# A change to a kernel

A Trainium2 kernel in raw Bass. Each change is traced through the code before it is run; then its result is given, and at the end why.

## The inputs

From the reference program:

~~~python
D_MODEL = 1024
BATCH = 1
SEQ = 512
DEPTH = 2
GRID_W = 64
CTX_LEN = 256
HEAD_DIM = 64
D_MIX = D_MODEL
W_SC = D_MIX // 4
W_CF = D_MIX // 4
W_GA = D_MIX // 4
W_WA = D_MIX - W_SC - W_CF - W_GA
N_HEADS_GA = W_GA // HEAD_DIM
N_KV_GA = N_HEADS_GA // 2
N_HEADS_WA = W_WA // HEAD_DIM
N_KV_WA = N_HEADS_WA // 2
SC_WIDTH = 3
CF_WIDTH = 31
WINDOW = 128
BLOCK = 128
ROPE_THETA = 10000.0
N_GROUPS = 4
N_PER_GROUP = 8
N_EXPERTS = N_GROUPS * N_PER_GROUP
TOP_K = 2
D_EXPERT = D_MODEL // 2
MOE_BLOCK = 128
NORM_EPS = 1e-6
NEG = -1e30
PROJ_SIZES = (W_SC, W_SC, W_SC, 2 * W_CF,
              W_GA, N_KV_GA * HEAD_DIM, N_KV_GA * HEAD_DIM,
              W_WA, N_KV_WA * HEAD_DIM, N_KV_WA * HEAD_DIM)
D_IN = sum(PROJ_SIZES)
kernel_name = 'hybrid_head_group_flow_block'
_drawn_inputs = setup_inputs
def setup_inputs(seed: int = 0) -> dict:
    key = jax.random.key(seed)
    ks = iter(jax.random.split(key, 27))
    L, D = DEPTH, D_MODEL
    def nrm(shape, scale):
        return jax.random.normal(next(ks), shape, jnp.float32) * scale
    def gain(shape):
        return 1.0 + nrm(shape, 0.05)
    return {
        'x': nrm((BATCH, SEQ, D), 1.0),
        'c': nrm((BATCH, D), 1.0),
        'ctx': nrm((BATCH, CTX_LEN, D), 1.0),
        'c_ctx': nrm((D,), 1.0),
        'mod_w': nrm((L, D, 6 * D), 0.5 * D ** -0.5),
        'mod_b': nrm((L, 6 * D), 0.02),
        'norm1_g': gain((L, D)),
        'norm2_g': gain((L, D)),
        'w_in': nrm((L, D, D_IN), D ** -0.5),
        'conv_a_w': nrm((L, SC_WIDTH, W_SC), SC_WIDTH ** -0.5),
        'conv_b_w': nrm((L, CF_WIDTH, W_CF), CF_WIDTH ** -0.5),
        'conv_b_b': nrm((L, W_CF), 0.02),
        'ln_b_g': gain((L, W_CF)),
        'ln_b_b': nrm((L, W_CF), 0.02),
        'qn_c_g': gain((L, HEAD_DIM)),
        'kn_c_g': gain((L, HEAD_DIM)),
        'qn_d_g': gain((L, HEAD_DIM)),
        'kn_d_g': gain((L, HEAD_DIM)),
        'sink_d': nrm((L, N_HEADS_WA), 0.5),
        'w_out': nrm((L, D_MIX, D), D_MIX ** -0.5),
        'rg_w': nrm((L, D, N_GROUPS), D ** -0.5),
        'rg_b': nrm((L, N_GROUPS), 0.01),
        're_w': nrm((L, D, N_EXPERTS), D ** -0.5),
        're_b': nrm((L, N_EXPERTS), 0.01),
        'e_gate': nrm((L, N_EXPERTS, D, D_EXPERT), D ** -0.5),
        'e_up': nrm((L, N_EXPERTS, D, D_EXPERT), D ** -0.5),
        'e_down': nrm((L, N_EXPERTS, D_EXPERT, D), D_EXPERT ** -0.5),
    }
def setup_inputs(seed=0):
    import zlib
    import numpy as np
    out = dict(_drawn_inputs(seed))
    spreads = {}
    factors = {'ctx': 2.824,
     'conv_b_b': 7.803,
     'ln_b_g': 5.269,
     'ln_b_b': 8.0,
     'qn_c_g': 8.0,
     'kn_c_g': 8.0,
     'qn_d_g': 8.0,
     'kn_d_g': 8.0,
     'sink_d': 8.0,
     'rg_b': 52.759,
     're_b': 6.211}
    for name, (base, spread) in spreads.items():
        noise = np.random.default_rng([zlib.crc32(name.encode()), seed]).standard_normal(out[name].shape)
        drawn = base * np.exp(spread * noise) if base else spread * noise
        out[name] = __import__('jax').numpy.asarray(drawn.astype(out[name].dtype))
    for name, factor in factors.items():
        out[name] = (out[name] * factor).astype(out[name].dtype)
    return out
~~~

## The kernel

This version passes the check below. Parts that the changes do not touch are left out, as marked.

~~~python
from contextlib import ExitStack
import concourse.bass as bass
from concourse import mybir
F32 = mybir.dt.float32
I32 = mybir.dt.int32
U32 = mybir.dt.uint32
ACT = mybir.ActivationFunctionType
ALU = mybir.AluOpType
AX = mybir.AxisListType
P = 128
D = 1024
KD = D // P
S = 512
C = 256
DEPTH = 2
XT, CT = S // P, C // P
NT = XT + CT
TOK = S + C
HD = 64
SCALE = HD ** -0.5
W_SC, W_CF, TAPS_A, TAPS_B = 256, 256, 3, 31
NG, NPG = 4, 8
NE = NG * NPG
DE = 512
B = 64
MAXB = NE + 2 * TOK // B
# ... lines 27 to 33 left out
for _name, _width in (("ident", P), ("ones", P), ("before", P), ("mask_prev", P), ("mask_next", P),
                      ("cos", XT * HD), ("sin", XT * HD), ("slot", 2 * B), ("limit", 2 * TOK // B // 2),
                      ("token", NT), ("slot_row", 1), ("half", 1), ("select", 2), ("eps", 1)):
# ... lines 37 to 40 left out
_at = 0
for _name, _width in (("norm1", KD), ("norm2", KD), ("mod_b", 6 * KD), ("conv_a", 2 * TAPS_A),
                      ("conv_b", 2 * TAPS_B), ("conv_bias", 2), ("ln_g", 2), ("ln_b", 2)):
    SMALL[_name] = (_at, _width)
    _at += _width
# ... lines 46 to 51 stand in the diff
def steps_before_attention(layer):
    conv = [("conv", ct) for ct in CONV_ORDER]
    qkv = [("qkv", u) for u in range(QKV_UNITS)]
    if layer:
        return conv + qkv
    mod = [("mod", n) for n in range(12 * DEPTH)]
    steps, mod = mod[:MOD_FIRST], mod[MOD_FIRST:]
    for n, step in enumerate(conv + qkv):
        beside = 2 if n == 9 else 0 if n in (14, 15, 21) else 1
        steps += [step, *mod[:beside]]
        mod = mod[beside:]
    return steps
MOD_FIRST = 4
MOD_CONV = MOD_FIRST + 11
def chunk_of(layer, step):
    kind, n = step
    if kind == "mod":
        return "mod", n // 12, n % 12 * 512, 512
    if kind == "conv":
        first = 768 if n >= 6 else 512 if n >= 4 else 0
        return "w_in", layer, first, 256 if first == 512 else 512
    return "w_in", layer, 1280 + n // NT * 512, 512
def chunks_before_experts(layer):
    chunks = []
    for step in steps_before_attention(layer):
        if chunk_of(layer, step) not in chunks:
            chunks.append(chunk_of(layer, step))
    return chunks + [("w_out", layer, c * 512, 512) for c in range(2)]
CHUNKS = [chunks_before_experts(layer) for layer in range(DEPTH)]
KINDS = ("gate", "up", "down")
HELD = 3
PIECES = [(kind, third) for third in range(HELD) for kind in KINDS]
# ... lines 84 to 93 stand in the diff
    return sum(EXPERTS_AT[third] for kind, third in PIECES if piece_slot(layer, kind, third) == slot)
def chunk_turn(layer, j):
    slot = chunk_slot(layer, j)
    before = sum(chunks_in(m, slot) + pieces_in(m, slot) for m in range(layer))
    return before + sum(chunk_slot(layer, i) == slot for i in range(j)) + 1
def piece_turn(layer, kind, third):
    slot = piece_slot(layer, kind, third)
    return sum(chunks_in(m, slot) + pieces_in(m, slot) for m in range(layer)) + chunks_in(layer, slot) + 1
def hybrid_flow_block(nc, x, ctx_tokens, conditions, consts, smalls, rows, w_mod, w_in, w_out, w_router,
                      e_gate, e_up, e_down, out):
    stack = ExitStack()
    with stack:
# ... lines 106 to 109 left out
        def sems(name):
            return [sem(f"{name}{layer}") for layer in range(DEPTH)]
        h2_dram = [nc.dram_tensor(f"h2_dram{l}", ((TOK, S)[l] * 2, D // 2), F32, kind="Internal").ap() for l in range(DEPTH)]
        y_dram = [nc.dram_tensor(f"y_dram{l}", ((2 * (TOK, S)[l] + B) * 2, D // 2), F32, kind="Internal").ap() for l in range(DEPTH)]
        ring = sb("ring", [P, SLOTS, SLOT])
        xres = sb("xres", [P, NT, D])
        r1 = sb("r1", [P, 6144])
        r2 = sb("r2", [P, 6144])
        r3 = sb("r3", [P, 6144])
# ... lines 119 to 129 left out
        qk_rstd = sb("qk_rstd", [P, 8])
        inverse = mod_row[:, 0:2 * P].rearrange("p (b n) -> p b n", b=2)
        inv_rows = mod_row[:, 2 * P:3 * P]
        stat = sb("stat", [P, 4, 4])
        nsink = sb("nsink", [P, DEPTH, 4])
        router_w = sb("router_w", [P, KD, NG + NE])
# ... lines 136 to 142 stand in the diff
        catT = r2[:, :].rearrange("p (k t) -> p k t", k=8)
        glu_w = 15 + S + 15 + C + 15
        glu = r2[:, 3072:3072 + 2 * glu_w].rearrange("p (i t) -> p i t", i=2)
# ... lines 146 to 151 stand in the diff
        xgT = r2[:, 4608:5120].rearrange("p (j h t) -> p j h t", j=4, h=2)
        silu = r2[:, 5120:5376]
        hid = r2[:, 5376:5632]
        hidT = r2[:, 5632:5888].rearrange("p (j h t) -> p j h t", j=2, h=2)
# ... lines 156 to 163 stand in the diff
        g1_b = r3[:, 0:2048].rearrange("p (j n) -> p j n", j=2)
        amp2_b = r3[:, 2048:4096].rearrange("p (j n) -> p j n", j=2)
        sh2_b = r3[:, 4096:6144].rearrange("p (j n) -> p j n", j=2)
        g2_b = r1[:, 4096:6144].rearrange("p (j n) -> p j n", j=2)
        y_pair = [v.rearrange("p (c n) -> p c n", c=2) for v in (
            r1[:, 0:2048], r1[:, 2048:4096], r2[:, 0:2048], r2[:, 2048:4096], r2[:, 4096:6144], r3[:, 4096:6144])]
        def part(first, *dims):
# ... lines 171 to 179 left out
        def cst(name):
            a, n = CONST[name]
            return const[:, a:a + n]
# ... lines 183 to 185 left out
        ident, ones = cst("ident"), cst("ones")
# ... lines 187 to 192 left out
        ps = stack.enter_context(nc.psum_tensor("ps", [P, 8, 512], F32))
        ps_flat = ps[:, :, :].rearrange("p b n -> p (b n)")
        consts_in = sem("consts_in")
        x_in = sem("x_in")
        slot_in = [sem(f"slot_in{s}_") for s in range(HELD * len(KINDS))]
# ... lines 198 to 200 left out
        mod_psum = sems("mod_psum")
        mod_rows, mod_turned, mod_ready = sem("mod_rows"), sem("mod_turned"), sem("mod_ready")
        xn_ready = sem("xn_ready")
        rms_std = sems("rms_std")
        h1_psum, h1_act, h1_vec = sem("h1_psum"), sem("h1_act"), sem("h1_vec")
        conv_psum, conv_act, conv_mul = sems("conv_psum"), sem("conv_act"), sem("conv_mul")
        pads_ready = sem("pads_ready")
        qkv_psum, qk_square, qk_sums, qk_stds = sem("qkv_psum"), sem("qk_square"), sem("qk_sums"), sem("qk_stds")
        qk_scaled, qk_ready, qkT_psum, qkT_ready = sem("qk_scaled"), sem("qk_ready"), sem("qkT_psum"), sem("qkT_ready")
        conv_done, ln_psum, ln_centred, ln_sq = sems("conv_done"), sem("ln_psum"), sem("ln_centred"), sem("ln_sq")
# ... lines 211 to 217 stand in the diff
        h2_ready, h2_stored = sems("h2_ready"), sems("h2_stored")
        h2T_psum, h2T_ready, logit_psum = sems("h2T_psum"), sems("h2T_ready"), sems("logit_psum")
        router_in = sem("router_in")
        route_exp, route_ask = sems("route_exp"), sems("route_ask")
        chosen, rank_psum, onehots, list_psum, route_done = (sems("chosen"), sems("rank_psum"), sems("onehots"),
                                                             sems("list_psum"), sems("route_done"))
        idx_copied, gathered, scattered = sems("idx_copied"), sems("gathered"), sems("scattered")
        gate_psum, up_psum, silu_ready, hid_ready = sems("gate_psum"), sems("up_psum"), sems("silu_ready"), sems("hid_ready")
        xgT_psum, xgT_ready, hidT_psum, hidT_ready = sems("xgT_psum"), sems("xgT_ready"), sems("hidT_psum"), sems("hidT_ready")
        hidT_second = sems("hidT_second")
        y_psum, y_ready = sems("y_psum"), sems("y_ready")
        y_loaded = [sem(f"y_loaded_tile{i}_") for i in range(NT)]
        y_scaled, y_weighted, x_done = sems("y_scaled"), sems("y_weighted"), sems("x_done")
        out_stored = sem("out_stored")
        xg_cleared = sem("xg_cleared")
        def tiles_of(layer):
# ... lines 234 to 243 stand in the diff
            return layer == 0 or i < XT
        LN_MEAN, LN_VAR = 7, 9
        TAPS_EARLY = 24
        CONV_ACT = {ct: n + 1 for n, ct in enumerate(CONV_ORDER[:8])}
        CONV_MUL = {4: 1, 5: 2}
        CONV_AT = {ct: n for n, ct in enumerate(CONV_ORDER)}
        VECTORS = [("g1", 16, g1_b), ("sh2", 24, sh2_b), ("amp2", None, amp2_b), ("g2", 40, g2_b)]
        def bc_list(layer):
            return [(n, m, dst, j) for n, m, dst in VECTORS for j, _, _ in streams_of(layer)]
# ... lines 253 to 271 left out
        def _(sp):
            sp.dma_start(const[:, :], consts).then_inc(consts_in, 16)
            sp.dma_start(small[:, :, :], smalls.rearrange("l p n -> p l n")).then_inc(consts_in, 16)
            sp.dma_start(cond[:, :, :], conditions).then_inc(consts_in, 16)
            for layer in range(DEPTH):
                sp.dma_start(row[:, layer, :], rows[layer].partition_broadcast(P)).then_inc(consts_in, 16)
            matrices = {"mod": w_mod, "w_in": w_in, "w_out": w_out}
            def used(layer, j):
                kind, m, a, _ = CHUNKS[layer][j]
                if kind == "mod":
                    return mod_psum[m], a // 512 + 1
                if kind == "w_in":
                    return {768: (conv_psum[m], 4), 0: (conv_psum[m], 8), 512: (conv_psum[m], 10),
                            1280: (qkv_psum, QKV_UNITS * m + NT), 1792: (qkv_psum, QKV_UNITS * m + 2 * NT)}[a]
                return out_psum[m], tiles_of(m) * (a // 512 + 1)
            def load_chunk(layer, j):
# ... lines 288 to 290 left out
                sp.dma_start(ring[:, slot, 0:KD * width], src).then_inc(slot_in[slot], 16)
            experts_of = {"gate": e_gate, "up": e_up, "down": e_down}
            def load_piece(layer, kind, third, e):
                src = experts_of[kind][layer, bass.ds(e, 1), :, :].rearrange("o p n -> p (o n)")
                slot = piece_slot(layer, kind, third)
                sp.dma_start(slot_ap(slot), src).then_inc(slot_in[slot], 16)
            def reload(layer, third, e):
                end = blocks_up_to(e - HELD)
                sp.wait_ge(gate_psum[layer], end)
                load_piece(layer, "gate", third, e)
                sp.wait_ge(up_psum[layer], end)
                load_piece(layer, "up", third, e)
                sp.wait_ge(y_psum[layer], end)
                load_piece(layer, "down", third, e)
            def blocks_up_to(e):
                return sp.value_load(blk_table[0:1, bass.ds(e + 1, 1)], min_val=1, max_val=MAXB)
# ... lines 307 to 314 stand in the diff
                            end = blocks_up_to(NE // HELD * HELD + third)
                        sp.wait_ge({"gate": gate_psum, "up": up_psum, "down": y_psum}[kind][layer - 1], end)
                        if j == 1:
                            for i in range(tiles_of(layer - 1)):
# ... lines 319 to 334 stand in the diff
                        reload(layer, third, HELD * turn + third)
                for third in range(NE % HELD):
                    reload(layer, third, NE // HELD * HELD + third)
        @block.tensor
        def _(pe):
            def wait_chunk(layer, j):
                pe.wait_ge(slot_in[chunk_slot(layer, j)], 16 * chunk_turn(layer, j))
            def mod_sums(n):
                wait_chunk(0, chunk_index(0, ("mod", n)))
                if n >= 2:
                    pe.wait_ge(mod_rows, n - 1 if n <= MOD_CONV else n)
                w = chunk_ap(0, chunk_index(0, ("mod", n)))
                for k in range(2):
                    for g in range(4):
                        mm = pe.matmul(ps[32 * g:32 * g + 32, mod_bank(n), :], cond[:, 2 * g + k, :], w[:, 2 * g + k, :],
                                       start=(k == 0), stop=(k == 1), tile_position=(0, 32 * g))
                mm.then_inc(mod_psum[n // 12], 1)
            def mod_turn(n):
                pe.wait_ge(mod_rows, n + 1)
                for t in range(4):
                    at = 8 * n + 2 * t
                    mm = pe.matmul(ps[:, turned_bank(n), at:at + 2], mod_row[:, t * P:(t + 1) * P], cst("select"),
                                   start=True, stop=True)
                mm.then_inc(mod_turned, 1)
            def h1_transposes(layer):
                for i in range(NT):
# ... lines 361 to 364 left out
                    for k in range(KD):
                        at = i % 2 * 1024 + k * P
                        mm = pe.transpose(ps_flat[:, at:at + P], xn[:, i, k * P:(k + 1) * P], ident)
                    mm.then_inc(h1_psum, 1)
            def conv_projection(layer, ct):
                _, _, first, _ = chunk_of(layer, ("conv", ct))
                n = chunk_index(layer, ("conv", ct))
                at = CONV_AT[ct]
# ... lines 373 to 377 left out
                if at >= 2:
                    pe.wait_ge(conv_act, 8 * layer + at - 1)
                w = chunk_ap(layer, n)
                col = ct * P - first
                for j, t0, tn in streams_of(layer):
                    for k in range(KD):
                        mm = pe.matmul(ps[:, (ct % 2) * 2 + j, 0:tn], w[:, k, col:col + P],
                                       h1T[:, t0 // P:(t0 + tn) // P, k, :], start=(k == 0), stop=(k == KD - 1))
                mm.then_inc(conv_psum[layer], 1)
# ... lines 387 to 400 stand in the diff
                if i == 0:
                    wait_chunk(layer, n)
                if u >= 2:
                    pe.wait_ge(qk_scaled, QKV_UNITS * layer + u - 1)
                elif layer == 0 and u == 1:
                    pe.wait_ge(mod_rows, MOD_CONV)
                c0 = 0 if is_full(layer, i) else 256
                for k in range(KD):
                    mm = pe.matmul(ps[:, 4 + u % 2, c0:512], h1T[:, i, k, :], chunk_ap(layer, n)[:, k, c0:512],
                                   start=(k == 0), stop=(k == KD - 1))
                mm.then_inc(qkv_psum, 1)
                if u >= 1:
                    qk_transposes(layer, u - 1)
            def ln_sums(layer, which):
# ... lines 415 to 419 left out
                    src = square
                for j, t0, tn in streams_of(layer):
                    for i in range(2):
                        mm = pe.matmul(ps[:, 2 + j, 0:tn], ones, src[:, i, t0:t0 + tn], start=(i == 0), stop=(i == 1))
# ... lines 424 to 473 stand in the diff
            def attention(layer):
                units = units_of(layer)
                pe.wait_ge(qkT_ready, QKV_UNITS * layer + NT)
                pe.wait_ge(ln_stds[layer], 1)
                scores(layer, 0, units[0])
                scores(layer, 1, units[1])
                qk_transposes(layer, QKV_UNITS - 1)
                pe.wait_ge(qkT_ready, QKV_UNITS * layer + QKV_UNITS)
# ... lines 482 to 491 left out
            def broadcast(layer, b):
                _, column, _, j = bc_list(layer)[b]
# ... lines 494 to 497 left out
                for k in range(KD):
                    value = amp[:, j, k:k + 1] if column is None else mod[:, layer, column + k, j:j + 1]
                    mm = pe.transpose(ps_flat[:, bc_bank(b) * 512 + k * P:bc_bank(b) * 512 + (k + 1) * P],
                                      value.to_broadcast([P, P]), ident)
                mm.then_inc(bc_psum[layer], 1)
            def h2_transposes(layer, i):
# ... lines 504 to 506 left out
                for k in range(KD):
                    mm = pe.transpose(ps_flat[:, 2048 + k * P:2048 + (k + 1) * P], h2_tok[:, i % 2, k * P:(k + 1) * P], ident)
                mm.then_inc(h2T_psum[layer], 1)
            def logits(layer, i):
# ... lines 511 to 513 left out
                for k in range(KD):
                    mm = pe.matmul(ps[:, 6, i * 36:(i + 1) * 36], h2T[:, i % 2, k, :], router_w[:, k, :],
                                   start=(k == 0), stop=(k == KD - 1))
                mm.then_inc(logit_psum[layer], 1)
            def out_projection(layer):
# ... lines 519 to 524 left out
                for u in range(2 * tiles):
# ... lines 526 to 533 left out
                    for k in range(8):
                        mm = pe.matmul(ps[:, u % 2, :], catT[:, k, i * P:(i + 1) * P], w[:, k, :],
# ... lines 536 to 553 left out
                pe.matmul(ps[:, 0, 0:tiles * NE], cst("before"), picked[:, 0:tiles, :], start=True, stop=False)
# ... lines 555 to 660 left out
        def _(ve):
            steps = [0]
            def own(ins):
                steps[0] += 1
                ins.then_inc(vec, 1)
# ... lines 666 to 715 left out
            def clear_pads(layer):
                for pads in ((cx, (0, 1 + S, 2 + S + C), 1), (glu, (0, 15 + S, 30 + S + C), 15)):
                    for at in pads[1]:
                        ins = nc.vector.memset(pads[0][:, :, at:at + pads[2]], 0.0)
                ins.then_inc(pads_ready, 1)
                ve.wait_ge(pads_ready, layer + 1)
            def conv_a_group(layer):
                w = sml(layer, "conv_a")
                for i in range(2):
                    ve.wait_ge(conv_act, 8 * layer + CONV_ACT[2 + i])
                    ve.wait_ge(conv_psum[layer], CONV_AT[4 + i] + 1)
                    for j, t0, tn in streams_of(layer):
                        at = t0 + 1 + j
                        ins = nc.vector.tensor_tensor(cx[:, i, at:at + tn], cx[:, i, at:at + tn],
# ... lines 730 to 747 left out
            def glu_product(layer):
                for i in range(2):
                    ve.wait_ge(conv_act, 8 * layer + CONV_ACT[8 + i])
                    for j, t0, tn in streams_of(layer):
                        at = t0 + 15 * (1 + j)
# ... lines 753 to 755 left out
            def conv_b_tap(layer, tap):
                w = sml(layer, "conv_b")
                ns = len(streams_of(layer))
                for i in range(2):
                    if tap:
                        settle(0 if tap == TAPS_B - 1 else ns)
                    for j, t0, tn in streams_of(layer):
# ... lines 763 to 769 left out
                        ins = nc.vector.scalar_tensor_tensor(out=dst, in0=src, scalar=wt, in1=dst,
                                                             op0=ALU.mult, op1=ALU.add)
                        if tap == TAPS_B - 1:
                            ins.then_inc(conv_done[layer], 1)
                        else:
                            own(ins)
            def rotate(layer, u):
                group, i = divmod(u, NT)
                full = is_full(layer, i)
                c0 = 0 if full else 256
                nh = 6 if full else 2
                h0 = 6 - nh
                gains = row[:, layer, group * 2 * HD:(group + 1) * 2 * HD]
                ve.wait_ge(qk_square, QKV_UNITS * layer + u + 1)
                nc.vector.tensor_reduce(qk_sum[:, h0:6], qk_tmp[:, c0:384].rearrange("p (h d) -> p h d", d=HD),
                                        AX.X, ALU.add).then_inc(qk_sums, 1)
                ve.wait_ge(qk_stds, QKV_UNITS * layer + u + 1)
                own(nc.vector.reciprocal(qk_rstd[:, h0:6], qk_std[:, h0:6]))
                settle()
                if u >= 1:
                    ve.wait_ge(qkT_psum, QKV_UNITS * layer + u)
                bank = ps[:, 4 + u % 2, c0:384].rearrange("p (h d) -> p h d", d=HD)
                heads = qk[:, c0:384].rearrange("p (h d) -> p h d", d=HD)
                if full:
                    own(nc.vector.tensor_tensor(qk[:, 0:256].rearrange("p (r kv d) -> p kv r d", r=2, kv=2),
# ... lines 795 to 806 stand in the diff
                                              gains[:, HD:2 * HD].unsqueeze(1).to_broadcast([P, 2, HD]), ALU.mult)
                if i >= XT:
                    ins.then_inc(qk_ready, 1)
                    return
                own(ins)
                settle()
                cos = cst("cos")[:, i * HD:(i + 1) * HD]
                sin = cst("sin")[:, i * HD:(i + 1) * HD]
                turned = qk_tmp.rearrange("p (h a b d) -> p h a b d", h=6, a=2, b=2)
                plain = qk.rearrange("p (h a b d) -> p h a b d", h=6, a=2, b=2)
                sins = sin.rearrange("p (a b d) -> p a b d", a=2, b=2)
                for b in range(2):
                    own(nc.vector.tensor_tensor(turned[:, :, :, b, :], plain[:, :, :, 1 - b, :],
                                                sins[:, :, b, :].unsqueeze(1).to_broadcast([P, 6, 2, 16]), ALU.mult))
# ... lines 821 to 834 stand in the diff
                    for j, t0, tn in streams_of(layer):
                        ins = nc.vector.scalar_tensor_tensor(out=catT[:, 2 + i, t0:t0 + tn], in0=ps[:, 2 + j, 0:tn],
                                                             scalar=-1.0 / W_CF, in1=catT[:, 2 + i, t0:t0 + tn],
                                                             op0=ALU.mult, op1=ALU.add)
                ins.then_inc(ln_centred, 1)
            def ln_scale(layer):
                n = S + (C if layer == 0 else 0)
                ve.wait_ge(ln_stds[layer], 1)
                own(nc.vector.reciprocal(ln_std[:, 0:n], ln_std[:, 0:n]))
                settle()
                for i in range(2):
                    nc.vector.tensor_tensor(catT[:, 2 + i, 0:n], catT[:, 2 + i, 0:n], ln_std[:, 0:n],
# ... lines 847 to 857 stand in the diff
                else:
                    h = 2 * kv + r
                    ins = nc.vector.tensor_scalar(stat[:, u % 4, 0:1], stat[:, u % 4, 3:4], -SCALE,
                                                  nsink[:, layer, h:h + 1], ALU.mult, ALU.min)
                ins.then_inc(neg_max[layer], 1)
            def unit_sum(layer, u, unit):
                _, group, _, _ = unit
                total = stat[:, u % 4, 1:2]
                if group == 1:
# ... lines 867 to 871 left out
                nc.vector.reciprocal(inverse[:, u // 2 % 2, u % 2 * HD:(u % 2 + 1) * HD],
                                     total.to_broadcast([P, HD])).then_inc(inv_ready[layer], 1)
            def pair_out(layer, pair, unit):
                i, group, kv, _ = unit
# ... lines 876 to 878 left out
                nc.vector.tensor_tensor(catT[:, 4 + 2 * group + kv, i * P:(i + 1) * P], ps[:, 6 + pair % 2, 0:P],
                                        inv_rows[:, :], ALU.mult).then_inc(o_ready[layer], 1)
# ... lines 881 to 891 left out
            def residual(layer, u):
# ... lines 893 to 901 left out
                nc.vector.tensor_tensor(scratch[:, u % 2, :], ps[:, u % 2, :], g1_b[:, j, cols], ALU.mult).then_inc(out_read[layer], 1)
                ve.wait_ge(out_read[layer], u + 1)
                nc.vector.tensor_tensor(xres[:, i, cols], xres[:, i, cols], scratch[:, u % 2, :], ALU.add).then_inc(x_mid[layer], 1)
            def norm2(layer, i):
# ... lines 906 to 917 left out
                nc.vector.tensor_tensor(h2_tok[:, i % 2, :], h2_tok[:, i % 2, :], sh2_b[:, j, :],
                                        ALU.add).then_inc(h2_ready[layer], 1)
            def route(layer):
# ... lines 921 to 930 left out
                index = part(1038, NT)[:, 0:t]
# ... lines 932 to 1125 left out
        def _(ac):
            steps = [0]
            def own(ins):
                steps[0] += 1
                ins.then_inc(act_step, 1)
# ... lines 1131 to 1145 left out
            def modulate(layer, i):
# ... lines 1147 to 1150 left out
                for k in range(KD // 2):
                    at = i % 2 * 1024 + k * P
                    ins = nc.scalar.activation(h1T[:, i, k, :], ps_flat[:, at:at + P], ACT.Identity,
# ... lines 1154 to 1167 left out
            def mod_sums(n):
# ... lines 1169 to 1171 left out
                nc.scalar.copy(mod_row[:, :], ps[:, mod_bank(n), :]).then_inc(mod_rows, 1)
            def conv_copies(layer, tiles):
                for ct in tiles:
# ... lines 1175 to 1178 left out
                    for j, t0, tn in streams_of(layer):
                        src = ps[:, i * 2 + j, 0:tn]
                        if ct < 2:
                            ins = nc.scalar.copy(catT[:, i, t0:t0 + tn], src)
                        elif ct < 4:
                            ins = nc.scalar.copy(cx[:, i, t0 + 1 + j:t0 + 1 + j + tn], src)
                        elif ct < 8:
                            ins = nc.scalar.copy(glu[:, i, t0 + 15 * (1 + j):t0 + 15 * (1 + j) + tn], src)
                        else:
                            ins = nc.scalar.activation(catT[:, 2 + i, t0:t0 + tn], src, ACT.Sigmoid)
                    ins.then_inc(conv_act, 1)
            def qkv_copies(layer, u):
                group, i = divmod(u, NT)
                full = is_full(layer, i)
                c0 = 0 if full else 256
                h0 = 0 if full else 4
                ac.wait_ge(qkv_psum, QKV_UNITS * layer + u + 1)
# ... lines 1196 to 1198 left out
                if u >= 1:
                    ac.wait_ge(qk_ready, QKV_UNITS * layer + u)
                nc.scalar.activation(qk_tmp[:, c0:384], ps[:, 4 + u % 2, c0:384], ACT.Square).then_inc(qk_square, 1)
                ac.wait_ge(qk_sums, QKV_UNITS * layer + u + 1)
                nc.scalar.activation(qk_std[:, h0:6], qk_sum[:, h0:6], ACT.Sqrt, bias=eps,
                                     scale=1.0 / HD).then_inc(qk_stds, 1)
# ... lines 1205 to 1209 left out
            def ln_roots(layer):
                n = S + (C if layer == 0 else 0)
                ac.wait_ge(ln_psum, 2 * layer + 2)
                nc.scalar.activation(ln_std[:, 0:n], ps_flat[:, 1024:1024 + n], ACT.Sqrt, bias=eps,
                                     scale=1.0 / W_CF).then_inc(ln_stds[layer], 1)
            def ln_silu(layer):
                n = S + (C if layer == 0 else 0)
                for i in range(2):
                    ac.wait_ge(ln_centred, 3 * layer + i + 2)
                    nc.scalar.activation(catT[:, 2 + i, 0:n], catT[:, 2 + i, 0:n], ACT.Silu,
                                         bias=sml(layer, "ln_b")[:, i:i + 1],
# ... lines 1221 to 1235 stand in the diff
                    h = 2 * kv + r
                    nc.scalar.activation(stat[:, u % 4, 2:3], row[:, layer, 4 * HD + h:4 * HD + h + 1], ACT.Exp,
# ... lines 1238 to 1261 stand in the diff
                    if u + 2 < len(units):
                        for v in (u + 2, u + 3):
                            unit_exp(layer, v, units[v])
            def store_broadcasts(layer, first, end):
                for b in range(first, end):
                    _, _, dst, j = bc_list(layer)[b]
                    ac.wait_ge(bc_psum[layer], b + 1)
                    at = bc_bank(b) * 512
                    if dst is g2_b:
                        ac.wait_ge(logit_psum[layer], tiles_of(layer))
                    nc.scalar.copy(dst[:, j, :], ps_flat[:, at:at + 1024]).then_inc(bc_ready[layer], 1)
# ... lines 1273 to 1281 left out
            def store_h2T(layer, i):
# ... lines 1283 to 1285 left out
                nc.scalar.copy(h2T[:, i % 2, :, :].rearrange("p k t -> p (k t)"), ps_flat[:, 2048:3072]).then_inc(h2T_ready[layer], 1)
            def experts(layer):
                ac.wait_ge(route_done[layer], 1)
                blocks = ac.value_load(blk_table[0:1, NE:NE + 1], min_val=1, max_val=MAXB)
                nc.scalar.copy(silu[:, 0:1], ssq[:, 0:1]).then_inc(y_ready[layer], 1)
# ... lines 1291 to 1297 left out
                def rows_out():
                    nc.scalar.copy(y_rows, ps[:, 3, :]).then_inc(y_ready[layer], 1)
# ... lines 1300 to 1317 left out
            for layer in range(DEPTH):
# ... lines 1319 to 1348 left out
                nc.scalar.activation(part(1092, NT, NG + 1)[:, 0:tiles, :], part(1062, NT, NG + 1)[:, 0:tiles, :],
                                     ACT.Exp).then_inc(route_exp[layer], 1)
# ... lines 1351 to 1355 left out
        def _(po):
            count = po.alloc_register("count")
            count_in = po.alloc_register("count_in")
            po.dma_start(xres[:, 0:XT, :], x.rearrange("o (i p) n -> p (o i) n", p=P)).then_inc(x_in, 16)
            po.dma_start(xres[:, XT:NT, :], ctx_tokens.rearrange("o (i p) n -> p (o i) n", p=P)).then_inc(x_in, 16)
            for layer in range(DEPTH):
                tiles = tiles_of(layer)
# ... lines 1363 to 1372 stand in the diff
                    po.wait_ge(h2_stored[layer], 16 * (i + 1))
                po.wait_ge(route_done[layer], 1)
                blocks = po.value_load(blk_table[0:1, NE:NE + 1], min_val=1, max_val=MAXB)
                def gather(q):
# ... lines 1377 to 1421 left out
                rows = 4 * tiles * P
# ... lines 1423 to 1425 left out
                for i in range(tiles):
                    po.wait_ge(y_weighted[layer], i + 1)
                    nc.gpsimd.tensor_tensor(xres[:, i, :], xres[:, i, :], y_pair[i][:, 0, :], ALU.add).then_inc(x_done[layer], 1)
# ... lines 1429 to 1431 left out
            po.wait_ge(out_stored, 16 * XT)
def shape_constants():
# ... lines 1434 to 1445 left out
    half = HD // 2
# ... lines 1447 to 1449 left out
    ac = (token % GRID_W).astype(np.float32)[:, None] * inv
# ... lines 1451 to 1463 left out
def kernel(**inputs):
# ... lines 1465 to 1479 left out
    smalls, rows = [], []
    for layer in range(DEPTH):
# ... lines 1482 to 1503 left out
    args = [nc.dram_tensor(k, v.shape, _mybir.dt.from_np(v.dtype), kind="ExternalInput").ap() for k, v in arrays.items()]
    for i, (shape, dtype) in enumerate(_OUTS):
        args.append(nc.dram_tensor(f"out_{i}_dram", shape, _mybir.dt.from_np(_np.dtype(dtype)), kind="ExternalOutput").ap())
# ... lines 1507 to 1510 left out
~~~

## The check

Each version is built for the chip and then run in the instruction-level simulator with its race detector on. The run must end, and the outputs must be finite and agree with the reference within bounds. A version can fail by a data race, a semaphore race, a deadlock, NaN or inf, wrong values, a read of memory that it has not written, or a refusal by the build. The simulator fills memory that was never written with NaN and refuses most reads of bytes that still belong to an earlier tile.

## Change 1, to the kernel above

~~~diff
--- before.py
+++ after.py
@@ -46,6 +46,7 @@
 N_SMALL = _at
 N_ROW = 4 * HD + 4 + NG + NE
 SLOTS = 6
+ROTATING = 5
 SLOT = 4096
 QKV_UNITS = 2 * NT
 CONV_ORDER = (6, 7, 8, 9, 0, 1, 2, 3, 4, 5)
@@ -84,10 +85,10 @@
 EXPERTS_AT = [len(range(third, NE, HELD)) for third in range(HELD)]
 TURN = [0, len(CHUNKS[0])]
 def chunk_slot(layer, j):
-    return (TURN[layer] + j) % SLOTS
+    return (TURN[layer] + j) % ROTATING
 def piece_slot(layer, kind, third):
     n = PIECES.index((kind, third))
-    return (TURN[layer] + len(CHUNKS[layer]) + n) % SLOTS if n < SLOTS else n
+    return (TURN[layer] + len(CHUNKS[layer]) + n) % ROTATING if n < ROTATING else n
 def chunks_in(layer, slot):
     return sum(chunk_slot(layer, j) == slot for j in range(len(CHUNKS[layer])))
 def pieces_in(layer, slot):
@@ -136,7 +137,6 @@
         h1T = r1[:, :].rearrange("p (i k t) -> p i k t", i=NT, k=KD)
         prob = r1[:, 0:1536].rearrange("p (b n) -> p b n", b=2)
         probT = r1[:, 1536:3072].rearrange("p (b n) -> p b n", b=2)
-        kT_pad = r1[:, 3072:6144].rearrange("p (g kv t) -> p g kv t", g=2, kv=2)
         h2T = r1[:, 0:2048].rearrange("p (b k t) -> p b k t", b=2, k=KD)
         h2_tok = r1[:, 2048:4096].rearrange("p (b n) -> p b n", b=2)
         scratch = r1[:, 4096:5120].rearrange("p (b n) -> p b n", b=2)
@@ -146,6 +146,7 @@
         square = r2[:, 3072:3072 + 1536].rearrange("p (i t) -> p i t", i=2)
         qk = r2[:, 4704:5088]
         qk_tmp = r2[:, 5088:5472]
+        q_twice = r2[:, 5472:5984]
         ln_std = r2[:, 3072:3072 + TOK]
         late_slots = [r2[:, 0:SLOT], r1[:, 0:SLOT], r3[:, 0:SLOT]]
         xg = r2[:, 4096:4608]
@@ -156,8 +157,8 @@
         y_rows = r3[:, 4608:5120]
         xn = r3[:, :].rearrange("p (i n) -> p i n", i=NT)
         v_tok = r3[:, 0:1536].rearrange("p (i n) -> p i n", i=NT)
-        qT = r3[:, 1536:4608].rearrange("p (i t) -> p i t", i=4)
-        kT = r3[:, 4608:6144].rearrange("p (i t) -> p i t", i=2)
+        qT = [v.rearrange("p (h t) -> p h t", h=4) for v in (r3[:, 1536:4608], ring[:, SLOTS - 1, 0:3072])]
+        kT = r3[:, 4608:6144].rearrange("p (g s t) -> p g s t", g=2, s=2)
         cx_w = 1 + S + 1 + C + 1
         cx = r3[:, 1536:1536 + 2 * cx_w].rearrange("p (i t) -> p i t", i=2)
         conv_a = r3[:, 4608:6144].rearrange("p (i t) -> p i t", i=2)
@@ -211,7 +212,6 @@
         ln_stds, ln_done = sems("ln_stds"), sems("ln_done")
         s_psum, neg_max, exp_done, sink_exp = sems("s_psum"), sems("neg_max"), sems("exp_done"), sems("sink_exp")
         pT_psum, pT_ready, o_psum, o_ready = sems("pT_psum"), sems("pT_ready"), sems("o_psum"), sems("o_ready")
-        keys_zeroed, keys_padded = sems("keys_zeroed"), sems("keys_padded")
         inv_ready = sems("inv_ready")
         amp_ready, bc_psum, bc_ready = sems("amp_ready"), sems("bc_psum"), sems("bc_ready")
         out_psum, out_read, x_mid = sems("out_psum"), sems("out_read"), sems("x_mid")
@@ -234,10 +234,18 @@
             return NT if layer == 0 else XT
         def streams_of(layer):
             return [(0, 0, S), (1, S, C)][:2 if layer == 0 else 1]
-        def key_tiles(layer, group, i):
-            if i >= XT:
-                return 0, 0
-            return (0, XT) if group == 0 else (max(i - 1, 0), min(i + 2, XT))
+        KEY_ORDER = ((0, 4, 2), (1, 5, 3))
+        def key_tiles(group, i):
+            near = range(XT) if group == 0 else range(max(i - 1, 0), min(i + 2, XT))
+            seen = [*(near if i < XT else ()), *range(XT, NT)]
+            return [[t for t in order if t in seen] for order in KEY_ORDER]
+        def key_span(group, i):
+            even, odd = key_tiles(group, i)
+            return 512 - len(even) * P, 512 + len(odd) * P
+        def key_columns(group, i):
+            lo, _ = key_span(group, i)
+            even, odd = key_tiles(group, i)
+            return [(t, lo + n * P) for n, t in enumerate(even + odd)]
         def units_of(layer):
             return [(i, g, kv, r) for i in range(tiles_of(layer)) for g in range(2) for kv in range(2) for r in range(2)]
         def is_full(layer, i):
@@ -307,8 +315,8 @@
             for layer in range(DEPTH):
                 n_chunks = len(CHUNKS[layer])
                 for j in range(n_chunks):
-                    if j >= SLOTS:
-                        sp.wait_ge(*used(layer, j - SLOTS))
+                    if j >= ROTATING:
+                        sp.wait_ge(*used(layer, j - ROTATING))
                     elif layer:
                         kind, third = PIECES[j]
                         if kind == "gate":
@@ -319,16 +327,19 @@
                                 sp.wait_ge(y_loaded[i], 16 * layer)
                     load_chunk(layer, j)
                 tiles = tiles_of(layer)
-                for n, (kind, third) in enumerate(PIECES):
-                    if n < SLOTS:
-                        sp.wait_ge(*used(layer, n_chunks + n - SLOTS))
-                    elif n == SLOTS:
+                for n in (0, 1, 2, 5, 3, 4, 6, 7, 8):
+                    if n < ROTATING:
+                        sp.wait_ge(*used(layer, n_chunks + n - ROTATING))
+                    elif n == 5:
+                        sp.wait_ge(s_psum[layer], len(units_of(layer)))
+                    elif n == 6:
                         sp.wait_ge(out_psum[layer], 2 * tiles)
-                    elif n == SLOTS + 1:
+                    elif n == 7:
                         sp.wait_ge(logit_psum[layer], tiles)
                         sp.wait_ge(h2_stored[layer], 16 * tiles)
                     else:
                         sp.wait_ge(route_done[layer], 1)
+                    kind, third = PIECES[n]
                     load_piece(layer, kind, third, third)
                 with sp.Fori(1, NE // HELD) as turn:
                     for third in range(HELD):
@@ -387,14 +398,14 @@
             def qk_transposes(layer, u):
                 i = u % NT
                 pe.wait_ge(qk_ready, QKV_UNITS * layer + u + 1)
-                if u >= 2:
-                    pe.wait_ge(qkT_ready, QKV_UNITS * layer + u - 1)
+                if u >= 1:
+                    pe.wait_ge(qkT_ready, QKV_UNITS * layer + u)
                 elif layer == 0:
                     pe.wait_ge(mod_rows, MOD_CONV)
                     pe.wait_ge(mod_ready, 3)
-                for r in range(2 if is_full(layer, i) else 0):
-                    pe.transpose(ps[:, 6 + u % 2, r * P:(r + 1) * P], qk[:, r * P:(r + 1) * P], ident)
-                pe.transpose(ps[:, 6 + u % 2, 2 * P:3 * P], qk[:, 256:384], ident).then_inc(qkT_psum, 1)
+                for h in range(4 if is_full(layer, i) else 0):
+                    pe.transpose(ps[:, 6, h * P:(h + 1) * P], q_twice[:, h * P:(h + 1) * P], ident)
+                pe.transpose(ps[:, 7, 0:P], qk[:, 256:384], ident).then_inc(qkT_psum, 1)
             def qkv_projection(layer, u):
                 i = u % NT
                 n = chunk_index(layer, ("qkv", u))
@@ -424,50 +435,44 @@
                 mm.then_inc(ln_psum, 1)
             def scores(layer, u, unit):
                 i, group, kv, r = unit
-                a, b = key_tiles(layer, group, i)
-                w = (b - a) * P
-                q = qT[:, group * 2 + r, i * P:(i + 1) * P]
+                lo, _ = key_span(group, i)
                 bank = (u % 2) * 2
                 if u >= 2:
                     pe.wait_ge(exp_done[layer], u - 1)
-                if u == 0 or u == 4:
-                    pe.wait_ge(keys_padded[layer], 2 * (group + 1))
-                if w:
-                    masks = []
-                    if group == 1 and i > 0:
-                        masks.append((512 - w, cst("mask_prev")))
-                    if group == 1 and i < XT - 1:
-                        masks.append((512 - P, cst("mask_next")))
-                    pe.matmul(ps[:, bank, 512 - w:512], q, kT_pad[:, group, kv, a * P:b * P], start=True, stop=not masks)
-                    for m, (at, mask) in enumerate(masks):
-                        pe.matmul(ps[:, bank, at:at + P], ident, mask, start=False, stop=m == len(masks) - 1)
-                pe.matmul(ps[:, bank + 1, 0:C], q, kT_pad[:, group, kv, S:TOK], start=True, stop=True).then_inc(s_psum[layer], 1)
+                masks = []
+                for t, at in key_columns(group, i):
+                    if group == 1 and t < XT and abs(t - i) == 1:
+                        masks.append((at, cst("mask_prev" if t < i else "mask_next")))
+                for half, (tiles, order) in enumerate(zip(key_tiles(group, i), KEY_ORDER)):
+                    rows = slice((kv ^ half) * HD, (kv ^ half) * HD + HD)
+                    first, n = order.index(tiles[0]) * P, len(tiles) * P
+                    at = lo if half == 0 else 0
+                    mm = pe.matmul(ps[:, bank + half, at:at + n], qT[group][rows, r * 2 + kv, i * P:(i + 1) * P],
+                                   kT[rows, group, half, first:first + n], start=True,
+                                   stop=not masks or half != (i + 1) % 2, tile_position=(rows.start, 0))
+                for m, (at, mask) in enumerate(masks):
+                    mm = pe.matmul(ps_flat[:, bank * 512 + at:bank * 512 + at + P], ident, mask,
+                                   start=False, stop=m == len(masks) - 1)
+                mm.then_inc(s_psum[layer], 1)
             def attend(layer, u, unit, last_pT):
                 i, group, kv, r = unit
-                a, b = key_tiles(layer, group, i)
-                tiles = list(range(a, b)) + list(range(XT, NT))
-                w = (b - a) * P
                 pe.wait_ge(exp_done[layer], u + 1)
                 if last_pT:
                     pe.wait_ge(*last_pT)
-                for n in range(len(tiles)):
-                    at = 512 - w + n * P
-                    mm = pe.transpose(ps_flat[:, 2048 + at:2048 + at + P], prob[:, u % 2, at:at + P], ident)
+                for _, at in key_columns(group, i):
+                    mm = pe.transpose(ps_flat[:, 2048 + at:2048 + at + P], prob[:, u % 2, at - P:at], ident)
                 mm.then_inc(pT_psum[layer], 1)
             def weigh(layer, pair, unit):
                 i, group, kv, _ = unit
-                a, b = key_tiles(layer, group, i)
-                tiles = list(range(a, b)) + list(range(XT, NT))
-                w = (b - a) * P
+                columns = key_columns(group, i)
                 pe.wait_ge(pT_ready[layer], 2 * pair + 2)
                 if pair >= 2:
                     pe.wait_ge(o_ready[layer], pair - 1)
-                for n, t in enumerate(tiles):
-                    at = 512 - w + n * P
+                for n, (t, at) in enumerate(columns):
                     for r in range(2):
                         mm = pe.matmul(ps[r * HD:(r + 1) * HD, 6 + pair % 2, 0:P],
                                        v_tok[:, t, group * P + kv * HD:group * P + (kv + 1) * HD],
-                                       probT[:, r, at:at + P], start=(n == 0), stop=(n == len(tiles) - 1),
+                                       probT[:, r, at - P:at], start=(n == 0), stop=(n == len(columns) - 1),
                                        tile_position=(0, r * HD))
                 pe.wait_ge(inv_ready[layer], 2 * pair + 2)
                 pe.transpose(ps[:, 6 + pair % 2, P:2 * P], inverse[:, pair % 2, :], ident).then_inc(o_psum[layer], 1)
@@ -795,12 +800,19 @@
                                                 bank[:, 0:4, :].rearrange("p (kv r) d -> p kv r d", kv=2),
                                                 qk_rstd[:, 0:4].rearrange("p (kv r) -> p kv r", kv=2).unsqueeze(3)
                                                 .to_broadcast([P, 2, 2, HD]), ALU.mult))
-                nc.vector.tensor_tensor(heads[:, nh - 2:nh, :], bank[:, nh - 2:nh, :],
-                                        qk_rstd[:, 4:6].unsqueeze(2).to_broadcast([P, 2, HD]),
-                                        ALU.mult).then_inc(qk_scaled, 1)
+                for kv in range(2):
+                    ins = nc.vector.tensor_scalar(heads[:, nh - 2 + (kv ^ i % 2), :], bank[:, nh - 2 + kv, :],
+                                                  qk_rstd[:, 4 + kv:5 + kv], None, ALU.mult)
+                ins.then_inc(qk_scaled, 1)
                 settle()
                 ve.wait_ge(qk_scaled, QKV_UNITS * layer + u + 1)
-                if full:
+                both = q_twice.rearrange("p (h c d) -> p h c d", h=4, c=2)
+                def twice(v):
+                    return v.rearrange("p (h d) -> p h d", h=4).unsqueeze(2).to_broadcast([P, 4, 2, HD])
+                if full and i >= XT:
+                    own(nc.vector.tensor_tensor(both, twice(qk[:, 0:256]),
+                                                gains[:, 0:HD].unsqueeze(1).unsqueeze(1).to_broadcast([P, 4, 2, HD]), ALU.mult))
+                elif full:
                     own(nc.vector.tensor_tensor(heads[:, 0:4, :], heads[:, 0:4, :],
                                                 gains[:, 0:HD].unsqueeze(1).to_broadcast([P, 4, HD]), ALU.mult))
                 ins = nc.vector.tensor_tensor(heads[:, nh - 2:nh, :], heads[:, nh - 2:nh, :],
@@ -821,14 +833,16 @@
                 settle()
                 own(nc.vector.tensor_tensor(heads, heads, cos.unsqueeze(1).to_broadcast([P, 6, HD]), ALU.mult))
                 settle()
-                nc.vector.tensor_tensor(qk[:, :], qk[:, :], qk_tmp[:, :], ALU.add).then_inc(qk_ready, 1)
+                own(nc.vector.tensor_tensor(both, twice(qk[:, 0:256]), twice(qk_tmp[:, 0:256]), ALU.add))
+                nc.vector.tensor_tensor(qk[:, 256:384], qk[:, 256:384], qk_tmp[:, 256:384], ALU.add).then_inc(qk_ready, 1)
             def store_qk(layer, u):
                 group, i = divmod(u, NT)
                 ve.wait_ge(qkT_psum, QKV_UNITS * layer + u + 1)
-                bank = ps[:, 6 + u % 2, 0:384].rearrange("p (r t) -> p r t", r=3)
                 if is_full(layer, i):
-                    own(nc.vector.tensor_copy(qT[:, group * 2:group * 2 + 2, i * P:(i + 1) * P], bank[:, 0:2, :]))
-                nc.vector.tensor_copy(kT[:, group, i * P:(i + 1) * P], bank[:, 2, :]).then_inc(qkT_ready, 1)
+                    own(nc.vector.tensor_copy(qT[group][:, :, i * P:(i + 1) * P],
+                                              ps[:, 6, :].rearrange("p (h t) -> p h t", h=4)))
+                first = KEY_ORDER[i % 2].index(i) * P
+                nc.vector.tensor_copy(kT[:, group, i % 2, first:first + P], ps[:, 7, 0:P]).then_inc(qkT_ready, 1)
             def ln_centre(layer):
                 ve.wait_ge(ln_psum, 2 * layer + 1)
                 for i in range(2):
@@ -847,11 +861,10 @@
                                             ALU.mult).then_inc(ln_centred, 1)
             def unit_max(layer, u, unit):
                 i, group, kv, r = unit
-                a, b = key_tiles(layer, group, i)
-                w = (b - a) * P
+                lo, hi = key_span(group, i)
                 base = (u % 2) * 1024
                 ve.wait_ge(s_psum[layer], u + 1)
-                own(nc.vector.tensor_reduce(stat[:, u % 4, 3:4], ps_flat[:, base + 512 - w:base + TOK], AX.X, ALU.max))
+                own(nc.vector.tensor_reduce(stat[:, u % 4, 3:4], ps_flat[:, base + lo:base + hi], AX.X, ALU.max))
                 settle()
                 if group == 0:
                     ins = nc.vector.tensor_scalar(stat[:, u % 4, 0:1], stat[:, u % 4, 3:4], -SCALE, None, ALU.mult)
@@ -1221,15 +1234,14 @@
                                          scale=sml(layer, "ln_g")[:, i:i + 1]).then_inc(ln_done[layer], 1)
             def unit_exp(layer, u, unit):
                 i, group, kv, r = unit
-                a, b = key_tiles(layer, group, i)
-                w = (b - a) * P
+                lo, hi = key_span(group, i)
                 base = (u % 2) * 1024
                 ac.wait_ge(neg_max[layer], u + 1)
                 if u >= 2:
                     ac.wait_ge(pT_psum[layer], u - 1)
                 if u >= 4:
                     ac.wait_ge(inv_ready[layer], u - 3)
-                nc.scalar.activation(prob[:, u % 2, 512 - w:TOK], ps_flat[:, base + 512 - w:base + TOK], ACT.Exp,
+                nc.scalar.activation(prob[:, u % 2, lo - P:hi - P], ps_flat[:, base + lo:base + hi], ACT.Exp,
                                      bias=stat[:, u % 4, 0:1], scale=SCALE,
                                      accum_out=stat[:, u % 4, 1:2]).then_inc(exp_done[layer], 1)
                 if group == 1:
@@ -1238,24 +1250,15 @@
                                          bias=stat[:, u % 4, 0:1]).then_inc(sink_exp[layer], 1)
             def unit_pT(layer, u, unit):
                 i, group, _, _ = unit
-                a, b = key_tiles(layer, group, i)
-                w = (b - a) * P
+                lo, hi = key_span(group, i)
                 ac.wait_ge(pT_psum[layer], u + 1)
                 if u >= 2:
                     ac.wait_ge(o_psum[layer], u // 2)
-                nc.scalar.copy(probT[:, u % 2, 512 - w:TOK], ps_flat[:, 2048 + 512 - w:2048 + TOK]).then_inc(pT_ready[layer], 1)
-            def pad_keys(layer, group):
-                ac.wait_ge(qkT_ready, QKV_UNITS * layer + NT * (group + 1))
-                ac.wait_ge(qkv_psum, QKV_UNITS * layer + QKV_UNITS)
-                ac.wait_ge(keys_zeroed[layer], 4)
-                for half, kv in ((slice(0, HD), 0), (slice(HD, P), 1)):
-                    nc.scalar.copy(kT_pad[half, group, kv, :], kT[half, group, :]).then_inc(keys_padded[layer], 1)
+                nc.scalar.copy(probT[:, u % 2, lo - P:hi - P], ps_flat[:, 2048 + lo:2048 + hi]).then_inc(pT_ready[layer], 1)
             def attention(layer):
                 units = units_of(layer)
-                pad_keys(layer, 0)
                 unit_exp(layer, 0, units[0])
                 unit_exp(layer, 1, units[1])
-                pad_keys(layer, 1)
                 for u in range(0, len(units), 2):
                     for v in (u, u + 1):
                         unit_pT(layer, v, units[v])
@@ -1363,10 +1366,6 @@
                 if layer:
                     po.wait_ge(logit_psum[layer - 1], tiles_of(layer - 1))
                 po.dma_start(router_w[:, :, :], w_router[layer].rearrange("(k p) n -> p k n", p=P)).then_inc(router_in, 16)
-                po.wait_ge(qkv_psum, QKV_UNITS * layer + QKV_UNITS)
-                for group in range(2):
-                    nc.gpsimd.memset(kT_pad[HD:P, group, 0, :], 0.0).then_inc(keys_zeroed[layer], 1)
-                    nc.gpsimd.memset(kT_pad[0:HD, group, 1, :], 0.0).then_inc(keys_zeroed[layer], 1)
                 for i in range(tiles):
                     po.wait_ge(h2_ready[layer], i + 1)
                     po.dma_start(h2_dram[layer].rearrange("(t h) n -> t (h n)", h=2)[i * P:(i + 1) * P, :], h2_tok[:, i % 2, :]).then_inc(h2_stored[layer], 16)
~~~

### Trace

1. The hunks, in order.
- `ROTATING = 5`: chunks and pieces 0-4 rotate over ring slots 0-4; pieces 5-8 use `slot_in[n]`.
- `kT_pad` is removed; `q_twice = r2[:, 5472:5984]` is new.
- `qT` becomes two views: `r3[:, 1536:4608]` and `ring[:, 5, 0:3072]`. `kT` is `[g, s, 384]`.
- `keys_zeroed` and `keys_padded` are removed.
- `KEY_ORDER`, `key_span` and `key_columns` are new; `key_tiles` is rewritten.
- SP: chunk waits use `ROTATING`, the pieces are reordered, piece 5 waits on `s_psum`.
- `qk_transposes`: four q heads into bank 6, keys into bank 7, wait `qkT_ready >= 12*layer+u`.
- `scores`: two 64-row matmuls on different row tiles into `bank` and `bank+1`, then masks.
- `attend`, `weigh`, `unit_max`, `unit_exp`, `unit_pT`: new columns, shifted by `P` in SBUF.
- `rotate`: key heads swapped on odd tiles, `q_twice` written. `store_qk` follows.
- `pad_keys` and the Pool memsets go.

2. Slots. There are 24 mod chunks, 5 `w_in` chunks and 2 `w_out` chunks, so layer 0 has at most 31 and layer 1 has 7. Are all 24 mod steps emitted? After the first 4, the 22 steps add 1 each, n=9 adds 2, and 14, 15, 21 add 0: 18+2 = 20. The total is 31. Layer 0 piece n<5 takes slot (31+n)%5 = 1,2,3,4,0 and waits on `used(31+n-5)`, chunks 26..30, slots 1,2,3,4,0. Layer 1 chunk j takes (31+j)%5, the slot of `PIECES[j]` of layer 0, which is the piece the `elif layer` branch waits on. Layer 1 pieces take (38+n)%5 = 3,4,0,1,2, against chunks 2..6 in slots 3,4,0,1,2. All three lists agree.

3. Can the shorter ring deadlock? Chunks are listed in order of first use, and chunk j needs chunk j-5 finished. The long-lived chunk is `w_in` 1280, used over six units (steps 10-15). Mods follow steps 10, 11, 12, 13, and none follow 14 and 15. So four chunks come between, and the fifth, 1792, waits for `qkv_psum >= 6`, reached at step 15 before step 16 needs it. Chunk 1792 has mods after steps 16-20, five chunks. The fifth, after step 20, is j+5 from 1792 and waits `used` = `qkv_psum >= 12`, which comes from step 21, unit 11.

4. That needs a recount. Mods left after the first 4: 20. Steps 0-8 take 9, step 9 takes 2 (11 = `MOD_CONV - MOD_FIRST`), steps 10-13 take 4 (15), steps 16-20 take 5 (20). The last is mod 23, placed after step 20 and before step 21. The chunk list from there: 1792 at index a, then mods 19, 20, 21, 22, 23 at a+1..a+5. Counting back from the end, `w_out` is 29 and 30, mod 23 is 28, mod 19 is 24, and 1792 is 23. Chunk 28 is loaded after `sp.wait_ge(*used(layer, j - ROTATING))` with j-5 = 23, which gives `1792: (qkv_psum, QKV_UNITS * m + 2 * NT)` = 12. Slots: 23%5 = 3 and 28%5 = 3. Under `SLOTS` = 6 it waited on chunk 22, mod 18, which is why the passing code has room for five mods after 1792.

5. Does PE reach unit 11 without chunk 28? In step order, `("mod", 23)` stands before `("qkv", 11)`. `mod_sums(23)` opens with `wait_chunk(0, chunk_index(0, ("mod", n)))`, which is `pe.wait_ge(slot_in[3], 16 * chunk_turn)`. PE has one instruction stream, so the wait holds back the unit 11 matmuls, whose last carries the twelfth `mm.then_inc(qkv_psum, 1)`. SP waits for 12, and PE stands at 11 waiting for SP's load. The PE loop that walks the steps is in the left-out lines 555-660. The printed lines define the step order, and `chunk_index` and `wait_chunk` work from it. The zeros at 14, 15 and 21 also fit a walk in that order.

6. The zeros deserve a test against the constant 6. For chunk 1280 (index 18; mods 15-18 at 19-22; 1792 at 23), six slots would permit five chunks in between, and there are four: 23-5 = 18 is the wait of step 3, met in time. For 1792, five mods follow before its last use, which six slots permit exactly and five do not. The diff leaves `beside` unchanged. The cycle is closed by three printed lines: the SP wait, the `used` entry and `wait_chunk`.

7. Earlier conv chunks. The mods 0-3 are chunks 0-3. Chunk 768 is index 4, used at steps 0-3, with mods at 5, 6, 7, 8. `w_in` 0 is index 9 and waits on `conv_psum >= 4`, given at step 3. It is used at steps 4-7, with mods at 10-13. Chunk 512 is index 14 and waits on `conv_psum >= 8`. It is used at steps 8-9, mods at 15, 16, 17; 1280 is 18. Chunk 19 waits on `conv_psum >= 10`, from step 9. These resolve, so PE advances to unit 10.

8. Is a fault met before that? `q_twice` begins at 5472, where `qk_tmp` ends; `glu` ends at 3072+2*813 = 4698. It is written in `rotate` after `ve.wait_ge(qkT_psum, ... + u)`, so the earlier transposes have read it. PE reads it after `qk_ready`; the `own(...)` write precedes the incrementing instruction on the same queue, the pattern `store_qk` uses for `qkT_ready`. For context tiles the write is directly followed by the key gain, which touches `qk[:, 256:384]` only.

9. Banks 6 and 7 are now single-buffered. PE waits `qkT_ready >= u`, the store of unit u-1. `mod_bank` and `turned_bank` are left out; unit 0 keeps its `mod_rows` and `mod_ready` waits, and whether later mods use bank 6 or 7 cannot be read. Unit 0 now writes bank 7, formerly first written by unit 1 behind the same waits. `qT[0]` covers the bytes of the old `qT`, and `kT` keeps its range. `qT[1]` in slot 5 is unused by chunks in layer 0. The `tensor_scalar` takes one PSUM tensor and an SBUF pointer scalar, and `kv ^ i % 2` parses as `kv ^ (i % 2)`.

10. Attention indices, briefly. Group 1, i=0: seen 0,1,4,5; even [0,4], odd [1,5]; span 256..768. i=2: even [4,2], first 128, odd [1,5,3]; span 256..896. i=3: even [4,2], odd [5,3]. All are contiguous in `KEY_ORDER`. The largest span is 128..896, and shifted by `P` it fits the 768 columns of `prob`. The two row tiles write different banks. For i=1 the masks lie in bank half 0 and are full-array matmuls following a row-tile matmul to that bank two instructions earlier. The Trainium skill, "PSUM — Partial Sum Buffer", says row tiles of one tiling mode collide in one bank; across modes the Trainium skill does not say. This lies after the cycle. Piece 5 waits on all of `s_psum` before overwriting `qT[1]`.

11. Weighing. The cycle of steps 4-6 does not depend on timing: chunk 28 needs unit 11, and unit 11 stands behind the wait for chunk 28. It arises in layer 0 before attention, so it ranks above the possible bank question of step 10. No earlier fault shows in the printed lines. The run is expected to stop with SP waiting on `qkv_psum >= 12` and PE on `slot_in[3]`.

Verdict before the run: it deadlocks (chance of passing: 6 in 100).

### Result

The version deadlocked.

~~~text
DeadlockException: Deadlock detected!
simulate(): machine quiescent with 10 timeline(s) still parked — deadlock:
  Core 0: SP waits for PE, PE waits for SP.
  The program has branches, so an instruction said to be still to come may never run.
  Core 0: SP is stuck at I-109 (DMACopy, kernel.py:299): qkv_psum (Sem130) is 11 and must be >= 12. PE I-1211 (Matmult, kernel.py:420) would add 1, but comes 16 instructions after I-1194, where PE is stuck; 12 more instructions would add to it.
  Core 0: PE is stuck at I-1194 (EventSemaphore, just before kernel.py:360): slot_in3_ (Sem105) is 80 and must be >= 96. SP I-109 (DMACopy, kernel.py:299) would add 16, but SP is stuck at it; 7 more instructions would add to it.
  Core 0: PL is stuck at I-7986 (DMACopy, kernel.py:1371): h2_ready0 (Sem177) is 0 and must be >= 1. DVE I-5527 (TensorTensor, kernel.py:931) would add 1, but comes 256 instructions after I-5032, where DVE is stuck; 5 more instructions would add to it.
  Core 0: DVE is stuck at I-5032 (TensorCopy, kernel.py:842): qkT_psum (Sem136) is 10 and must be >= 11. PE I-1218 (Matmult, kernel.py:408) would add 1, but comes 22 instructions after I-1194, where PE is stuck; 13 more instructions would
~~~

## Trying a fix

Steps 4 and 5 found it: SP at kernel.py:299 has `qkv_psum` 11 of 12, and PE has `slot_in3_` 80 of 96. Five mods follow chunk 1792 before unit 11; five slots permit four. Placing one mod after step 15 keeps `MOD_CONV` and `ROTATING`.

~~~diff
--- before.py
+++ after.py
@@ -59,5 +59,5 @@
     steps, mod = mod[:MOD_FIRST], mod[MOD_FIRST:]
     for n, step in enumerate(conv + qkv):
-        beside = 2 if n == 9 else 0 if n in (14, 15, 21) else 1
+        beside = 2 if n == 9 else 0 if n in (14, 16, 21) else 1
         steps += [step, *mod[:beside]]
         mod = mod[beside:]
~~~

Mod 19 becomes chunk 23, waiting for `qkv_psum >= 6`, which step 15 supplies. Chunk 1792 becomes 24, mods 20-23 take 25-28, and chunk 29 alone waits for twelve units. The total stays 31, so slots and piece turns agree. The other engines likely walk the same list; a left-out step number could disagree. Attention, never reached, may hide a fault in its row tiles or in slot 5. Passing is more likely than not. Chance of passing: 75 in 100.

The patched version passed the check.

The run confirms the new order: with mod 19 after step 15 and none after step 16, the check passes; a chip was not tried. The patch cures the cycle, adds no wait and keeps all of change 1; it gives up only the mod beside unit 6. Leaving out the mod after any of steps 17-20 instead would keep the same count. That the other engines follow the list was a guess at left-out lines.

## Why change 1 failed

The rule that decides the case comes from the code: `used(layer, j - ROTATING)` makes chunk j wait for the last use of the chunk `ROTATING` places earlier, so at most `ROTATING - 1` new chunks may be needed before that last use. Before the change the distance was `SLOTS` = 6, and mod 23's chunk waited on mod 18's, which was already finished. A chip would hang too (not run): the Trainium skill, "Debugging Trainium Hangs", names unsatisfiable semaphore waits as a cause.

The trace in hindsight. Step 4 decided it, and its indices, slots and count hold. Step 5 rested on the left-out PE loop walking `steps_before_attention` in order, which the message bears out. Step 9 left `mod_bank` and `turned_bank` unread; no fault there showed before the deadlock or in the patched version. The bank doubt of step 10 was not reached in the failing run. The patched version keeps the same `scores` lines, so the check accepts them; for a chip the doubt stays open.

To carry over. When a change shortens a ring of prefetch slots, or moves or adds chunks in it, and a reload waits on the last use of chunk j minus the ring length, number the chunks in the consumer's order and count, for each chunk used over several steps, the new chunks needed before its last use. That count must stay below the ring length.
